# A change to a kernel

A Trainium2 kernel in Tile. Each change is traced through the code before it is run; then its result is given, and at the end why.

## The inputs

From the reference program:

~~~python
D_MODEL = 1024
BATCH = 1
SEQ = 256
DEPTH = 2
N_MIXERS = 4
ALPHA = (2 * DEPTH) ** 0.25
BETA = (8 * DEPTH) ** -0.25
LN_EPS = 1e-5
ML_HEADS = 4
ML_DV = D_MODEL // ML_HEADS
ML_DK = ML_DV // 2
ML_CHUNK = 64
ML_IN = 2 * ML_HEADS * ML_DK + 2 * D_MODEL + 4 * ML_HEADS
GLA_HEADS = 4
GLA_DK = D_MODEL // 2 // GLA_HEADS
GLA_DV = D_MODEL // GLA_HEADS
GLA_RANK = 16
GLA_TAU = 16.0
GLA_CHUNK = 32
GLA_IN = 2 * GLA_HEADS * GLA_DK + 2 * D_MODEL + 2 * GLA_RANK
LRU_WIDTH = D_MODEL
LRU_BLOCKS = 4
LRU_BW = LRU_WIDTH // LRU_BLOCKS
CONV_WIDTH = 4
LRU_C = 8.0
LRU_IN = 2 * LRU_WIDTH
MLA_HEADS = 8
MLA_NOPE = 128
MLA_ROPE = 64
MLA_DV = 128
MLA_Q_RANK = 384
MLA_KV_RANK = 256
MLA_IN = MLA_Q_RANK + MLA_KV_RANK + MLA_ROPE
ROPE_THETA = 10000.0
Q_BLOCK = 128
N_EXPERTS = 16
EXPERT_FF = 1024
CAPACITY_FACTOR = 2
N_MLSTM = (DEPTH - 0 + N_MIXERS - 1) // N_MIXERS
N_GLA = (DEPTH - 1 + N_MIXERS - 1) // N_MIXERS
N_LRU = (DEPTH - 2 + N_MIXERS - 1) // N_MIXERS
HEAD_DIM = 64
def setup_inputs(seed=0):
    out = dict(first_inputs(seed))
    for name, value in second_inputs(seed + 1).items():
        if name != "x":
            out[name + "_2"] = value
    for name, value in third_inputs(seed + 2).items():
        if name != "x":
            out[name + "_3"] = value
    return out
def setup_inputs(seed=0):
    import zlib
    import numpy as np
    out = dict(_drawn_inputs(seed))
    spreads = {}
    factors = {'mlstm_norm_g': 3.41,
     'gla_norm_g': 3.893,
     'l0_norm_g_2': 4.005,
     'l0_nsa_gate_b_2': 5.298,
     'l0_cmp_pe_k_2': 8.0,
     'mem_norm_g_2': 8.0,
     'pool_scale_3': 2.822,
     'c_w_in_3': 5.794,
     'c_w_out_3': 5.714,
     'rel_bias_3': 8.0,
     'final_norm_3': 2.789}
    for name, (base, spread) in spreads.items():
        noise = np.random.default_rng([zlib.crc32(name.encode()), seed]).standard_normal(out[name].shape)
        drawn = base * np.exp(spread * noise) if base else spread * noise
        out[name] = jnp.asarray(drawn.astype(out[name].dtype))
    for name, factor in factors.items():
        out[name] = (out[name] * factor).astype(out[name].dtype)
    return out
~~~

## The kernel

This version passes the check below. Parts that the changes do not touch are left out, as marked.

~~~python
import math
from contextlib import ExitStack
import numpy as np
import concourse.bass as bass
import concourse.tile as tile
from concourse import mybir
from concourse._compat import with_exitstack
import concourse._compat as _compat
def _quiet(msg, *args, **kwargs):
    kwargs.pop("level", None)
_compat.warn_once_per_call_stack = _quiet
_compat.log.warn_once_per_call_stack = _quiet
# ... lines 13 to 21 left out
OP = mybir.AluOpType
AX = mybir.AxisListType
PSUM = bass.MemoryType.PSUM
D = 1024
T = 256
P = 128
NT = 2
ALPHA = 4.0 ** 0.25
NEG = -1.0e30
def _consts():
# ... lines 32 to 48 left out
    wl = np.zeros((P, 2, 6, 2, 64), np.float32)
    pm = np.zeros((P, 7, P), np.float32)
    u, x = i[:, None], i[None, :]
    for l in range(7):
# ... lines 53 to 55 left out
        if l < 6:
            wl[:, 0, l, 0] = ((u >= m) & (u <= x))[:, odd]
            wl[:, 0, l, 1] = ((u > x) & (u < m))[:, ~odd]
            wl[:, 1, l, 0] = ((u >= x) & (u < m))[:, ~odd]
            wl[:, 1, l, 1] = ((u >= m) & (u < x))[:, odd]
        pm[:, l] = (u // (2 * w) == x // (2 * w)) & (u // w != x // w)
    c["c_gla"] = wl.reshape(P, 2, 6, P)
# ... lines 63 to 95 left out
class Net:
    def __init__(self, ctx, tc, a):
# ... lines 98 to 106 left out
        self.ps = pool("ps", 8, space=PSUM)
# ... lines 108 to 111 left out
        self.ident = self.const.tile([P, P], F32, name="ident")
        nc.scalar.dma_start(self.ident, a["c_ident"])
# ... lines 114 to 116 left out
        nc.vector.tensor_copy(self.identb, self.ident)
# ... lines 118 to 124 left out
    def plan(self, *jobs):
        for w, kt, c0, n in jobs:
            nk = max(d for d in range(1, kt + 1) if kt % d == 0 and d * n <= 2048)
            m = max(d for d in range(1, nk + 1) if nk % d == 0 and d * n <= 1024)
            for r0 in range(0, kt, nk):
# ... lines 130 to 135 left out
    def ahead(self):
        nc = self.nc
        while self.done < min(self.use + LOOK, self.limit):
# ... lines 139 to 144 left out
            h = self.split_p.tile([P, 1024], F32R, tag="wh", name="wh")
            l = self.split_p.tile([P, 1024], F32R, tag="wl", name="wl")
# ... lines 147 to 152 left out
    def piece(self, n):
        self.ahead()
        m, h, l, n_ = self.ready.pop(self.use)
        assert n_ == n, (n_, n)
        self.use += 1
        self.ahead()
        return m, h, l
    def back(self, *gens):
        self.bg.extend(gens)
    def pump(self, n=1):
        for _ in range(n):
            while self.bg:
                try:
                    next(self.bg[0])
                    break
                except StopIteration:
                    self.bg.pop(0)
    def drain(self):
        while self.bg:
            self.pump()
    def bank(self, shape, dt=F32):
        return self.ps.tile(shape, dt, tag="ps", name="ps")
    def dense(self, xT, kt, n, evac):
        nc = self.nc
        xh, xl = xT
        ps = [self.bank([P, 512])[:, :n] for _ in range(NT)]
        k0 = 0
        while k0 < kt:
            m, wh, wl = self.piece(n)
            for k in range(m):
                kk = k0 + k
                for t in range(NT):
                    s = slice(t * P, (t + 1) * P)
                    nc.tensor.matmul(ps[t], xh[:, kk, s], wh[:, k], start=kk == 0, stop=False)
                    nc.tensor.matmul(ps[t], xh[:, kk, s], wl[:, k], start=False, stop=False)
                    nc.tensor.matmul(ps[t], xl[:, kk, s], wh[:, k], start=False, stop=kk == kt - 1)
            k0 += m
            if k0 == kt:
                for t in range(NT):
                    evac(t, ps[t])
            yield
    def dense_T(self, xT, kt, n, evac):
        nc = self.nc
        xh, xl = xT
        nt = n // P
        ps = [self.bank([P, 2, T]) for _ in range(0, nt, 2)]
        k0 = 0
        while k0 < kt:
            m, wh, wl = self.piece(n)
            for k in range(m):
                kk = k0 + k
                for j in range(nt):
                    o, s = ps[j // 2][:, j % 2], slice(j * P, (j + 1) * P)
                    kw = dict(skip_group_check=True)
                    nc.tensor.matmul(o, wh[:, k, s], xh[:, kk], start=kk == 0 and j % 2 == 0, stop=False, **kw)
                    nc.tensor.matmul(o, wh[:, k, s], xl[:, kk], start=False, stop=False, **kw)
                    nc.tensor.matmul(o, wl[:, k, s], xh[:, kk], start=False, stop=kk == kt - 1, **kw)
            k0 += m
            if k0 == kt:
# ... lines 212 to 217 stand in the diff
        nc = self.nc
        yh, yl = yT
        j = 0
        while j < nk:
            m, wh, wl = self.piece(D)
            for k in range(m):
                first, last = o["k"] == 0, o["k"] == o["kt"] - 1
                for t in range(NT):
                    s = slice(t * P, (t + 1) * P)
                    for c in range(2):
                        cs = slice(c * 512, (c + 1) * 512)
                        for wt, y, f, l in ((wh, yh, first, False), (wl, yh, False, False), (wh, yl, False, last)):
                            nc.tensor.matmul(o["ps"][t][c], y[:, j + k, s], wt[:, k, cs], start=f, stop=l)
                o["k"] += 1
            j += m
            yield
    def out_end(self, o, xs, ys):
        nc, x = self.nc, self.x
        for c in range(2):
            for t in range(NT):
                s = slice(c * 512, (c + 1) * 512)
                if ys == 1.0:
                    nc.vector.scalar_tensor_tensor(x[:, t, s], x[:, t, s], xs, o["ps"][t][c], op0=OP.mult, op1=OP.add)
                else:
                    nc.vector.scalar_tensor_tensor(x[:, t, s], o["ps"][t][c], ys, x[:, t, s], op0=OP.mult, op1=OP.add)
    def bcast(self, ap, n, tag="bc"):
        t = self.bc.tile([P, n], F32, tag=tag, name=tag)
        self.nc.gpsimd.dma_start(t, bass.AP(tensor=ap.tensor, offset=ap.offset, ap=[[0, P], [1, n]]))
        return t
    def rsqrt(self, v, shape, eps, scale=1.0, pool=None):
        nc = self.nc
        pool = pool or self.sm
        s, y, q = (pool.tile(shape, F32, tag=f"rs_{n}", name=f"rs_{n}") for n in "syq")
        nc.vector.tensor_scalar(s, v, scale, eps, op0=OP.mult, op1=OP.add)
        yi, si = y.bitcast(I32), s.bitcast(I32)
        nc.vector.tensor_scalar(yi, si, 1, None, op0=OP.logical_shift_right)
        nc.vector.tensor_scalar(yi, yi, -1, 1597463007, op0=OP.mult, op1=OP.add)
        for _ in range(3):
            nc.vector.tensor_tensor(q, y, y, op=OP.mult)
            nc.vector.scalar_tensor_tensor(q, q, -0.5, s, op0=OP.mult, op1=OP.mult)
            nc.vector.scalar_tensor_tensor(y, q, 1.5, y, op0=OP.add, op1=OP.mult)
        return y
    def xT_tiles(self):
        return tuple(self.xtp.tile([P, 8, T], F32R, tag=t, name=t) for t in ("xTh", "xTl"))
    def yT_tiles(self, pool, kt, bufs=2):
        return tuple(pool.tile([P, kt, T], F32R, tag=t, name=t, bufs=bufs) for t in ("yTh", "yTl"))
    def to_T(self, src, w, dst, gain=None):
        nc = self.nc
        h, l = dst
        for j in range(0, w // P, 2):
            pt = self.bank([P, 2, T])
            for i in range(2):
                for t in range(NT):
                    nc.tensor.transpose(pt[:, i, t * P:(t + 1) * P], src[:, t, (j + i) * P:(j + i + 1) * P], self.ident)
            if gain is None:
                nc.scalar.activation(h[:, j:j + 2], pt, AF.Copy)
                nc.vector.tensor_tensor(l[:, j:j + 2], pt, h[:, j:j + 2], op=OP.subtract)
            else:
                for i in range(2):
                    g = gain[:, j + i:j + i + 1]
                    nc.scalar.activation(h[:, j + i], pt[:, i], AF.Copy, scale=g)
                    nc.vector.scalar_tensor_tensor(l[:, j + i], pt[:, i], g, h[:, j + i], op0=OP.mult, op1=OP.subtract)
    def stats(self, xs, c, out_mv):
        nc = self.nc
        st = self.sm.tile([P, 2, 6], F32, tag="st6", name="st6")
        w = xs.shape[-1] // c
        for i in range(c):
            nc.vector.bn_stats(st[:, i], xs[:, i * w:(i + 1) * w])
        nc.vector.bn_aggr(out_mv, st[:, :c])
    def layer_norm(self, g, b):
        nc, x = self.nc, self.x
        for t in range(NT):
            mv = self.sm.tile([P, 2], F32, tag="ln_mv", name="ln_mv")
            self.stats(x[:, t], 2, mv)
            r = self.rsqrt(mv[:, 1:], [P, 1], 1e-5)
            nmr = self.sm.tile([P, 1], F32, tag="ln_nmr", name="ln_nmr")
            nc.vector.scalar_tensor_tensor(nmr, mv[:, :1], -1.0, r, op0=OP.mult, op1=OP.mult)
            for c in range(2):
                s = slice(c * 512, (c + 1) * 512)
                nc.scalar.activation(x[:, t, s], x[:, t, s], AF.Identity, bias=nmr, scale=r)
                nc.vector.tensor_tensor(x[:, t, s], x[:, t, s], g[:, s], op=OP.mult)
                nc.vector.tensor_tensor(x[:, t, s], x[:, t, s], b[:, s], op=OP.add)
    def log_sigmoid(self, out, f, e):
        nc = self.nc
        nc.scalar.activation(e, f, AF.Abs)
        nc.scalar.activation(e, e, AF.Exp, scale=-1.0)
        nc.scalar.activation(e, e, AF.Ln, bias=1.0)
        nc.vector.scalar_tensor_tensor(out, f, 0.0, e, op0=OP.min, op1=OP.subtract)
    def mlstm_plan(self):
        w, wo = self.a["mlstm_w_in"][0], self.a["mlstm_w_out"][0]
        self.plan((w, 8, 3072, 16), *((w, 8, c, 512) for c in (512, 0, 1024, 1536, 2048, 2560)), (wo, 8, 0, D),
                  (self.a["moe_router"][0], 8, 0, 16))
    def mlstm(self):
        nc, a, x = self.nc, self.a, self.x
        H, DK, DV = 4, 128, 256
        tri = self.tri
        with self.tc.tile_pool(name="ml", bufs=1) as po, self.tc.tile_pool(name="ml2", bufs=2) as p2:
            sel = po.tile([4, 4, P], F32, name="sel")
            nc.scalar.dma_start(sel, a["c_sel"])
            gb = po.tile([P, 16], F32, name="gb")
            ap = a["mlstm_gate_b"]
            nc.scalar.dma_start(gb, bass.AP(tensor=ap.tensor, offset=ap.offset, ap=[[0, P], [1, 16]]))
            ng = self.bcast(a["mlstm_norm_g"], D)
# ... lines 321 to 328 stand in the diff
            sg = po.tile([P, NT, D], F32, name="sg")
            def ev_v(c):
                return lambda t, ps: nc.scalar.activation(v[:, t, c * 512:(c + 1) * 512], ps, AF.Copy)
            def ev_o(c):
                s = slice(c * 512, (c + 1) * 512)
                def ev(t, ps):
# ... lines 335 to 346 stand in the diff
            self.pump(1)
            pb = self.bank([P, NT, 2, H])
            for d in range(2):
                for t in range(NT):
                    far = t == 1 - d
                    nc.tensor.matmul(pb[:, t, d], tri[:, d], lf[:, t, d], start=True, stop=not far)
                    if far:
                        nc.tensor.matmul(pb[:, t, d], tri[:, 2], lf[:, 1 - t, d], start=False, stop=True)
            nc.vector.tensor_copy(B, pb)
            av = po.tile([P, NT, 2, H], F32, name="av")
            nc.vector.tensor_tensor(av, gt[:, :, :, 0, :], B, op=OP.subtract)
            self.pump(1)
            pa = self.bank([4, 2, T])
            for d in range(2):
                for t in range(NT):
                    nc.tensor.transpose(pa[:, d, t * P:(t + 1) * P], av[:, t, d], self.ident)
            mm = [po.tile([4, 2, 384], F32, name=f"mm{i}") for i in range(2)]
            for i in range(2):
                nc.gpsimd.memset(mm[i], 0.0)
            nc.vector.tensor_scalar(mm[0][:, 0, 128:], pa[:, 0], 0.0, None, op0=OP.max)
            nc.vector.tensor_scalar(mm[0][:, 1, :256], pa[:, 1], 0.0, None, op0=OP.max)
            for i in range(8):
                s, o, n = mm[i % 2], mm[1 - i % 2], 1 << i
                nc.vector.tensor_tensor(o[:, 0, 128:], s[:, 0, 128:], s[:, 0, 128 - n:384 - n], op=OP.max)
                nc.vector.tensor_tensor(o[:, 1, :256], s[:, 1, :256], s[:, 1, n:256 + n], op=OP.max)
                if i % 3 == 2:
                    self.pump(1)
            M = [mm[0][:, 0, 128:], mm[0][:, 1, :256]]
            self.pump(2)
            pm = self.bank([P, NT, 2, H])
            for d in range(2):
                for t in range(NT):
                    nc.tensor.transpose(pm[:, t, d], M[d][:, t * P:(t + 1) * P], self.ident[:4, :4])
            lim = po.tile([P, NT, 2, H], F32, name="lim")
            nc.vector.tensor_tensor(lim, pm, B, op=OP.add)
            nc.scalar.activation(lim, lim, AF.Exp, scale=-1.0)
            self.pump(1)
            W = [po.tile([P, 2, 384], F32, name=f"W{h}") for h in range(H)]
            for h in range(H):
                pe = [self.bank([P, 384]) for _ in range(2)]
                for t in range(NT):
                    o, r = (pe[0][:, :256], M[0]) if t == 0 else (pe[0][:, 256:], M[0][:, 128:])
                    nc.tensor.matmul(o, sel[:, h], r, start=True, stop=False)
                    nc.tensor.matmul(o[:, :P], self.identb, self.negb[:, 0], start=False, stop=True)
                for t in range(NT):
                    o, r = (pe[1][:, :128], M[1][:, :128]) if t == 0 else (pe[1][:, 128:], M[1])
                    nc.tensor.matmul(o, sel[:, h], r, start=True, stop=False)
                    nc.tensor.matmul(o[:, -P:], self.identb, self.negb[:, 1], start=False, stop=True)
                E = p2.tile([P, 2, 384], F32, tag="E", name="E")
                nc.scalar.activation(E[:, 0, :256], pe[0][:, :256], AF.Exp, bias=av[:, 0, 0, h:h + 1])
                nc.scalar.activation(E[:, 0, 256:], pe[0][:, 256:], AF.Exp, bias=av[:, 1, 0, h:h + 1])
                nc.scalar.activation(E[:, 1, :128], pe[1][:, :128], AF.Exp, bias=av[:, 0, 1, h:h + 1])
                nc.scalar.activation(E[:, 1, 128:], pe[1][:, 128:], AF.Exp, bias=av[:, 1, 1, h:h + 1])
                pS = self.bank([P, NT, T])
                for t in range(NT):
                    nc.tensor.matmul(pS[:, t], kT[:, h, t * P:(t + 1) * P], qT[:, h], start=True, stop=True)
# ... lines 403 to 409 left out
            for h in range(H):
# ... lines 411 to 421 left out
                            nc.tensor.matmul(pd[:, t, d:d + 1], wt, tri[:, 2, :1], start=i == 0, stop=i == len(pp) - 1)
                rd = p2.tile([P, NT, 2], F32, tag="rd", name="rd")
                nc.scalar.activation(rd, pd, AF.Abs)
                nc.vector.tensor_tensor(rd, rd, lim[:, :, :, h], op=OP.max)
                nc.vector.reciprocal(rd, rd)
                for t in range(NT):
                    hs = hh[:, t, h * DV:(h + 1) * DV]
                    nc.scalar.activation(hs, pn[t][:, 0], AF.Copy, scale=rd[:, t, :1])
                    nc.vector.scalar_tensor_tensor(hs, pn[t][:, 1], rd[:, t, 1:], hs, op0=OP.mult, op1=OP.add)
                    self.stats(hs, 1, mv[:, t, h])
                self.pump(2)
            self.drain()
            self.heads_out(po, hh, mv, sg, H, DV)
            self.layer_norm(*self.ln_gb(0, 0))
    def ln_gb(self, i, j):
        return self.bcast(self.a["ln_g"][i, j], D), self.bcast(self.a["ln_b"][i, j], D)
    def heads_out(self, po, hh, mv, sg, H, DV):
        nc = self.nc
        r = self.rsqrt(mv[:, :, :, 1], [P, NT, H], 1e-5)
        op = self.out_begin(8)
        full = self.xT_tiles()
        for h in range(H + 1):
            if h < H:
                s = slice(h * DV, (h + 1) * DV)
                for t in range(NT):
                    nc.vector.tensor_scalar(hh[:, t, s], hh[:, t, s], mv[:, t, h, :1], r[:, t, h:h + 1],
                                            op0=OP.subtract, op1=OP.mult)
                    nc.vector.tensor_tensor(hh[:, t, s], hh[:, t, s], sg[:, t, s], op=OP.mult)
                yT = tuple(q[:, 2 * h:2 * h + 2] for q in full)
                self.to_T(hh[:, :, s], DV, yT)
                self.back(self.out_feed(op, yT, 2))
            if h:
                self.pump(2)
        self.drain()
        self.out_end(op, ALPHA, 1.0)
    def gla_plan(self):
        w, wo = self.a["gla_w_in"][0], self.a["gla_w_out"][0]
        self.plan((w, 8, 3072, 32), *((w, 8, c, 512) for c in (512, 0, 1024, 1536, 2048, 2560)), (wo, 8, 0, D),
                  (self.a["moe_router"][1], 8, 0, 16))
    def gla(self):
        nc, a, x = self.nc, self.a, self.x
        H, DK, DV = 4, 128, 256
        with self.tc.tile_pool(name="gl", bufs=1) as po, self.tc.tile_pool(name="gl2", bufs=2) as p2:
            wl = po.tile([P, 2, 6, P], F32R, name="wl")
            nc.gpsimd.dma_start(wl, a["c_gla"])
            wt = po.tile([P, 6, P], F32R, name="wt")
            nc.gpsimd.dma_start(wt, a["c_glatop"])
            pair = po.tile([P, 7, P], mybir.dt.uint8, name="pair")
            nc.gpsimd.dma_start(pair, a["c_pair"])
            sg = po.tile([P, NT, D], F32, name="sg")
            gw = sg[:32, 0].rearrange("p (d n) -> p d n", d=2)
            nc.gpsimd.memset(gw, 0.0)
            nc.gpsimd.dma_start(gw[:16, 0], a["gla_gate_w"][0, 0])
            nc.gpsimd.dma_start(gw[16:, 1], a["gla_gate_w"][0, 1])
            gb = self.bcast(a["gla_gate_b"], 1024)
# ... lines 477 to 483 stand in the diff
            def ev_v(c):
                return lambda t, ps: nc.scalar.activation(v[:, t, c * 512:(c + 1) * 512], ps, AF.Copy)
            def ev_o(c):
                s = slice(c * 512, (c + 1) * 512)
                def ev(t, ps):
# ... lines 489 to 505 stand in the diff
            e = p2.tile([P, 16 * P], F32, tag="qk", name="e").rearrange("p (t d n) -> p t d n", t=NT, d=2)
            for t in range(NT):
                for d in range(2):
                    pl = self.bank([P, 512])
                    nc.tensor.matmul(pl, glT[:, t * P:(t + 1) * P], gw[:, d], start=True, stop=True)
                    nc.vector.tensor_tensor(f[:, t, d], pl, gb[:, d * 512:(d + 1) * 512], op=OP.add)
            nc.scalar.activation(e, f, AF.Abs)
            nc.scalar.activation(e, e, AF.Exp, scale=-1.0)
            self.pump(1)
            nc.scalar.activation(e, e, AF.Ln, bias=1.0)
            self.pump(1)
            for t in range(NT):
                nc.vector.scalar_tensor_tensor(f[:, t], f[:, t], 0.0, e[:, t], op0=OP.min, op1=OP.subtract)
                nc.scalar.activation(la[0][:, t], f[:, t], AF.Copy)
                nc.vector.tensor_tensor(la[1][:, t], f[:, t], la[0][:, t], op=OP.subtract)
                self.pump(2)
            hx = po.tile([P, NT, D], F32, tag="hx", name="hx")
            mv = po.tile([P, NT, H, 2], F32, name="mv")
            def decays(h, t):
                qk = p2.tile([P, 16, P], F32, tag="qk", name="qk")
                hs = slice(h * DK, (h + 1) * DK)
                kw = dict(skip_group_check=True)
                for b in range(4):
                    px = self.bank([P, 4, P])
                    flat = px.rearrange("p a b -> p (a b)")
                    first = True
                    if b < 3:
                        for l in (2 * b, 2 * b + 1):
                            w = 64 >> l
                            for d in range(2):
                                off = (l % 2) * 256 + (w if d == 0 else 0)
                                step = 128 - w if d == 0 else 128 + w
                                o = bass.AP(tensor=flat.tensor, offset=flat.offset + off,
                                            ap=[flat.ap[0], [step, 2], [2 * w, 64 // w], [1, w]])
                                for s in la:
                                    nc.tensor.matmul(o, s[:, t, d, hs], wl[:, d, l], start=first, stop=s is la[1], **kw)
                                    first = False
                    else:
                        dq, dk, iq, ik = ((1, 0, 0, 1), (0, 1, 2, 3))[t]
                        for j, d, i in ((0, 0, 4), (0, 1, 5), (1, dq, iq), (2, dk, ik)):
                            for s in la:
                                nc.tensor.matmul(px[:, j], s[:, t, d, hs], wt[:, i], start=first, stop=s is la[1], **kw)
                                first = False
                    n = 4 if b < 3 else 3
                    nc.scalar.activation(qk[:, 4 * b:4 * b + n], px[:, :n], AF.Exp, scale=1.0 / 16)
                q_, k_ = qT[:, h, t * P:(t + 1) * P], kT[:, h, t * P:(t + 1) * P]
                mul = lambda eng, o, y, n: eng.tensor_tensor(o, o, y[:, None, :].to_broadcast([P, n, P]), op=OP.mult)
                mul(nc.vector, qk[:, 0:12:2], q_, 6)
                mul(nc.gpsimd, qk[:, 1:12:2], k_, 6)
                mul(nc.vector, qk[:, 12:14], q_, 2)
                mul(nc.gpsimd, qk[:, 14:15], k_, 1)
                return qk
            def scores(h, t, qk, S):
                s = slice(t * P, (t + 1) * P)
                p0, p1 = self.bank([P, 4, P]), self.bank([P, 4, P])
                nc.tensor.matmul(p1[:, 3], kT[:, h, s], qT[:, h, s], start=True, stop=True)
# ... lines 562 to 599 left out
    def moe(self, i, mem=False):
        nc, a, x = self.nc, self.a, self.x
        E, CAP, EX = 16, 32, 3
        with self.tc.tile_pool(name="moe", bufs=1) as po, self.tc.tile_pool(name="moex", bufs=EX) as px, \
# ... lines 604 to 608 left out
            steps = [(g, name, k0, nk) for g in range(4) for name in ("moe_w_gate", "moe_w_up", "moe_w_down")
                     for k0, nk in ((0, 2), (2, 2), (4, 2), (6, 1), (7, 1))]
            count = [0]
            def load(g, name, k0, nk):
                out = []
                for e in range(4):
# ... lines 615 to 619 left out
                    else:
                        tag = "wh" if k0 == 6 else "wl"
                        r = self.split_p.tile([P, 1024], F32, tag=tag, name=tag)
                    rv = r.rearrange("p (k n) -> p k n", k=nk)
                    nc.sync.dma_start(rv, a[name][i, 4 * g + e].rearrange("(p k) n -> p k n", k=8)[:, k0:k0 + nk])
# ... lines 625 to 634 left out
            for _ in self.dense(xT, 8, E, ev_r):
# ... lines 636 to 640 left out
            for t in range(NT):
                nc.tensor.transpose(pa[:, t * P:(t + 1) * P], aff[:, t], self.ident)
            at = [po.tile([E, T], F32, name=f"at{j}") for j in range(3)]
            nc.vector.tensor_copy(at[0], pa)
            xh, xl = self.xT_tiles()
            for t in range(NT):
                xv = x[:, t].rearrange("p (m k) -> p k m", k=8)
                h_, l_ = (q[:, 4 * t:4 * t + 4].rearrange("p a (b m) -> p (a b) m", m=P) for q in (xh, xl))
# ... lines 649 to 660 left out
            for t in range(NT):
                nc.tensor.transpose(pm[:, t], mT[:, t * P:(t + 1) * P], self.ident[:E, :E])
# ... lines 663 to 672 left out
            for t in range(NT):
                nc.vector.tensor_tensor(Pm[:, t], slot[:, t, :, None].to_broadcast([P, E, CAP]),
                                        slots[:, None, :].to_broadcast([P, E, CAP]), op=OP.is_equal)
            xin = po.tile([P, 8, E * CAP], F32, name="xin")
            for k in range(8):
                pg = self.bank([P, 512])
                j = 0
                for t in range(NT):
                    for s in (xh, xl):
                        xs = s[:, 4 * t + k // 2, (k % 2) * P:(k % 2 + 1) * P]
                        nc.tensor.matmul(pg, xs, Pm[:, t].rearrange("p e c -> p (e c)"), start=j == 0, stop=j == 3)
                        j += 1
                if k % 2:
                    nc.vector.tensor_copy(xin[:, k], pg)
                else:
                    nc.scalar.activation(xin[:, k], pg, AF.Copy)
# ... lines 689 to 691 left out
            def late():
                for g in range(0, 4, 2):
                    pt = self.bank([P, 2, T])
                    for gg in range(2):
                        for t in range(NT):
                            nc.tensor.transpose(pt[:, gg, t * P:(t + 1) * P], Pf[:, t, g + gg], self.ident)
# ... lines 698 to 704 left out
                nc.vector.tensor_reduce(gv, gvt, axis=AX.X, op=OP.add)
# ... lines 706 to 711 left out
            def expert_mm(lhs):
                ps = [self.bank([P, 512]) for _ in range(2)]
                for _ in range(5):
                    g, name, k0, nk = next(it)
                    ws = load(g, name, k0, nk)
                    if g:
                        self.pump(1)
                    for k in range(nk):
                        for c in range(2):
                            for e in range(4):
                                kk = k0 + k
                                nc.tensor.matmul(ps[c][32 * e:32 * e + 32], lhs(kk, e), ws[e][:, k, c * 512:(c + 1) * 512],
                                                 start=kk == 0, stop=kk == 7, tile_position=(0, 32 * e))
                return ps
            for g in range(4):
                hsb = p2.tile([P, 1024], F32, tag="hsb", name="hsb", bufs=1)
                lhs_in = lambda k, e: xin[:, k, (4 * g + e) * 32:(4 * g + e + 1) * 32]
                pg = expert_mm(lhs_in)
                for c in range(2):
                    nc.scalar.activation(hsb[:, c * 512:(c + 1) * 512], pg[c], AF.Silu)
# ... lines 732 to 737 left out
                for k in range(0, 8, 4):
                    pt = self.bank([P, 4, P])
                    for kk in range(4):
                        nc.tensor.transpose(pt[:, kk], hv[:, k + kk], self.ident)
# ... lines 742 to 760 left out
            for t in range(NT):
                for c in range(2):
                    s = slice(c * 512, (c + 1) * 512)
                    nc.vector.scalar_tensor_tensor(x[:, t, s], x[:, t, s], ALPHA, py[t][c], op0=OP.mult, op1=OP.add)
# ... lines 765 to 767 left out
    def sin_cos(self, p, ang, shape, name):
# ... lines 769 to 773 left out
        for nm, shift in (("cos", 0.25), ("sin", 0.0)):
            k = p.tile(shape, F32, tag="sc_k", name="sc_k")
            o = self.const.tile(shape, F32, name=f"{name}_{nm}")
            nc.vector.tensor_scalar(k, ang, 1.0 / two_pi, shift, op0=OP.mult, op1=OP.add)
            nc.vector.tensor_scalar(k, k, 12582912.0, None, op0=OP.add)
            nc.vector.tensor_scalar(k, k, -12582912.0, None, op0=OP.add)
            nc.vector.scalar_tensor_tensor(o, k, -c1, ang, op0=OP.mult, op1=OP.add)
            nc.vector.scalar_tensor_tensor(o, k, -c2, o, op0=OP.mult, op1=OP.add)
            nc.vector.scalar_tensor_tensor(o, k, -c3, o, op0=OP.mult, op1=OP.add)
            if shift:
                nc.vector.tensor_scalar(o, o, math.pi / 2, None, op0=OP.add)
# ... lines 785 to 794 left out
    def rstd(self, src, p, scale=1.0):
# ... lines 796 to 799 left out
        nc.vector.tensor_tensor(ss, s2[:, :, 0], s2[:, :, 1], op=OP.add)
# ... lines 801 to 803 left out
    def prep(self):
        nc, a = self.nc, self.a
        with self.tc.tile_pool(name="prep", bufs=1) as p:
# ... lines 807 to 819 left out
            nc.tensor.transpose(pt, rows, self.ident[:80, :80])
# ... lines 821 to 849 left out
    def mem(self):
# ... lines 851 to 859 left out
        for i in range(2):
# ... lines 861 to 863 left out
            self.back(self.dense_T(mT, 8, 256, lambda j, ps, k=k: nc.scalar.activation(k[:, j:j + 2], ps, AF.Copy)),
                      self.dense(mT, 8, 256, lambda t, ps, v=v: nc.vector.tensor_copy(v[:, t], ps)))
    def pre(self, i, p):
        xT = self.xT_tiles()
        self.to_T(self.x, D, xT, gain=self.gains[:, i])
        return xT, self.rstd(self.x, p)
    def spread(self, r, p):
# ... lines 871 to 873 left out
        for t in range(NT):
            nc.vector.tensor_scalar(dg[:, t], self.ident, r[:, t:t + 1], None, op0=OP.mult)
# ... lines 876 to 879 left out
    def later(self, fn):
        fn()
        yield
# ... lines 883 to 885 left out
    def attend(self, p2, n, q_of, k_of, v_of, done, causal=True, mask=None, bias=None):
# ... lines 887 to 898 left out
        def scores(i):
# ... lines 900 to 904 left out
            if mask is not None:
                nc.tensor.matmul(ps, self.identb, mask(t)[:, None, :].to_broadcast([P, m, wd]), start=False, stop=True, **kw)
            elif causal:
                nc.tensor.matmul(ps[:, :, wd - P:], self.identb, self.negb[:, 1][:, None, :].to_broadcast([P, m, P]),
# ... lines 909 to 912 left out
            for j, h in enumerate(hs):
                o, src, sc = pr[:, j * wd:(j + 1) * wd], ps[:, j], 1.0
                if bias is not None:
                    nc.vector.tensor_tensor_reduce(out=o, in0=ps[:, j], in1=bias(h, t, wd), scale=-1.0, scalar=3.0e38,
                                                   op0=OP.add, op1=OP.min, accum_out=mx[t][:, h:h + 1])
# ... lines 918 to 920 left out
        def turn(i):
# ... lines 922 to 925 left out
            for j in range(nb):
                nc.tensor.transpose(pt[:, j], pr[:, j * P:(j + 1) * P], self.ident)
# ... lines 928 to 942 left out
        for i in range(len(groups) + 2):
# ... lines 944 to 947 left out
            yield
# ... lines 949 to 955 left out
    def even(self):
        nc, a = self.nc, self.a
        with self.tc.tile_pool(name="ev", bufs=1) as po, self.tc.tile_pool(name="ev2", bufs=2) as p2:
            gb = po.tile([P, 24], F32, name="gb")
            ap = a["l0_nsa_gate_b_2"]
            nc.gpsimd.dma_start(gb, bass.AP(tensor=ap.tensor, offset=ap.offset, ap=[[0, P], [1, 24]]))
# ... lines 962 to 982 left out
            def rot(dst, ps, t, nh):
# ... lines 984 to 986 left out
                cb = cos[:, t][:, None, None, :].to_broadcast([P, nh, 2, 32])
                sb = sin[:, t][:, None, :].to_broadcast([P, nh, 32])
# ... lines 989 to 992 left out
                nc.gpsimd.tensor_tensor(o[:, :, 1], o[:, :, 1], tm[:, :, 1], op=OP.add)
            def turned(o, src, scale=1.0):
                nt = o.shape[1]
                for j in range(0, nt, 2):
                    pt = self.bank([P, 2, T])
                    for i in range(2):
                        for t in range(NT):
                            nc.tensor.transpose(pt[:, i, t * P:(t + 1) * P], src(t, j + i), self.ident)
                    nc.scalar.activation(o[:, j:j + 2], pt, AF.Copy, scale=scale)
            def rotated():
                tmp = p2.tile([P, NT, 512], F32, tag="rq", name="rq")
                return tmp, self.dense(xT, 8, 512, lambda t, ps: rot(tmp[:, t], ps, t, 8))
# ... lines 1005 to 1021 left out
            def ev2(t, ps):
                dup(1, t, ps[:, :128])
                nc.scalar.activation(nvw[:, t], ps[:, 128:256], AF.Copy, scale=r[:, t:t + 1])
                nc.vector.scalar_tensor_tensor(gates[:, t], ps[:, 256:280], r[:, t:t + 1], gb, op0=OP.mult, op1=OP.add)
# ... lines 1026 to 1034 left out
            self.back(self.dense(xT, 8, 512, ev1), g_nq, self.dense(xT, 8, 280, ev2))
# ... lines 1036 to 1039 left out
            for j, nm in enumerate("kv"):
                nc.tensor.transpose(pp[:, j], pe[nm].rearrange("l g d -> l (g d)"), self.ident[:32, :32])
# ... lines 1042 to 1065 left out
            nc.vector.tensor_scalar(gates, gates, 1.0, None, op0=OP.add)
# ... lines 1067 to 1074 left out
            self.back(g_mq, g_mk, turn_later(mqT, mq_, 0.125),
                      self.dense(xT, 8, 512, lambda t, ps: nc.scalar.activation(mv[:, t], ps, AF.Copy, scale=r[:, t:t + 1])),
                      turn_later(mkT, mk_), self.dense(xT, 8, 512, ev_e),
                      self.dense(xT, 8, 512, ev_z(0, 512)), self.dense(xT, 8, 512, ev_z(512, 512)))
# ... lines 1079 to 1087 left out
            nc.vector.tensor_copy(hv, hid[1][:, None, :].to_broadcast([P, 4, 16]))
# ... lines 1089 to 1095 left out
            nc.vector.tensor_tensor(vcb, bd[:, :, None].to_broadcast([P, 8, 64]), pv[:, None, :].to_broadcast([P, 8, 64]), op=OP.mult)
# ... lines 1097 to 1099 left out
            def compressed():
# ... lines 1101 to 1106 left out
                cb = lambda j, n=8: cm[:, j][:, :, None, :].to_broadcast([P, NT, n, 16])
                for i in range(2):
                    nc.vector.tensor_tensor(sc[:, :, i::2], cb(0, 4), ps[i], op=OP.add)
                mx = po.tile([P, NT, 8], F32, name="cmx")
                nc.vector.tensor_reduce(mx, sc, axis=AX.X, op=OP.max)
                nc.vector.tensor_tensor(sc, sc, mx[:, :, :, None].to_broadcast([P, NT, 8, 16]), op=OP.subtract)
                nc.scalar.activation(sc, sc, AF.Exp)
                nc.vector.tensor_tensor(sc, sc, cb(1), op=OP.mult)
                nc.vector.tensor_reduce(mx, sc, axis=AX.X, op=OP.add)
# ... lines 1116 to 1118 left out
                yield
                pt = self.bank([P, NT, P])
                for t in range(NT):
                    nc.tensor.transpose(pt[:, t], sc[:, t].rearrange("p h n -> p (h n)"), self.ident)
                pcT = po.tile([P, NT, P], F32, name="pcT")
                nc.vector.tensor_copy(pcT, pt)
                yield
                for t in range(NT):
                    pc = self.bank([P, 8, 64])
                    nc.tensor.matmul(pc, pcT[:, t], vcb, start=True, stop=True)
                    nc.vector.tensor_tensor(yv[:, t, :8], pc, mx[:, t, :, None].to_broadcast([P, 8, 64]), op=OP.mult)
            def part(br):
                def done(t, ps, rc):
                    nc.vector.tensor_tensor(rc, rc, gates[:, t, 8 + 8 * br:16 + 8 * br], op=OP.mult)
                    tm = p2.tile([P, 512], F32, tag="rot", name="ot").rearrange("p (h d) -> p h d", d=64)
                    nc.vector.tensor_tensor(tm, ps, rc[:, :, None].to_broadcast([P, 8, 64]), op=OP.mult)
                    nc.gpsimd.tensor_tensor(yv[:, t, :8], yv[:, t, :8], tm, op=OP.add)
                return done
            def whole(y0, n):
                return lambda t, ps, rc: nc.vector.tensor_tensor(yv[:, t, y0:y0 + n], ps,
                                                                 rc[:, :, None].to_broadcast([P, n, 64]), op=OP.mult)
# ... lines 1140 to 1156 left out
            for k in range(0, 10, 2):
# ... lines 1158 to 1160 left out
                self.back(self.out_feed(op, yT, 2))
# ... lines 1162 to 1170 left out
    def odd(self):
        nc, a = self.nc, self.a
        H, DV = 4, 512
        with self.tc.tile_pool(name="od", bufs=1) as po, self.tc.tile_pool(name="od2", bufs=2) as p2:
# ... lines 1175 to 1188 left out
            def turn_eq():
                pt = self.bank([P, 2, T])
                for i in range(2):
                    for t in range(NT):
                        nc.tensor.transpose(pt[:, i, t * P:(t + 1) * P], eq[:, t, i * P:(i + 1) * P], self.ident)
                nc.scalar.activation(eqT, pt, AF.Copy)
            qk = [po.tile([P, 8, T], F32, tag=f"rqk{i}", name=f"rqk{i}") for i in range(2)]
            cb = cos[:, None, :].to_broadcast([P, 2, T])
            def ev_rot(i, c):
                def ev(j, ps):
# ... lines 1199 to 1204 left out
                    nc.gpsimd.tensor_tensor(o[:, 1], o[:, 1], tm[:, 1], op=OP.add)
# ... lines 1206 to 1209 left out
            def g_v(h):
                return self.dense(xT, 8, DV, lambda t, ps: nc.scalar.activation(v[h % 2][:, t], ps, AF.Copy, scale=r[:, t:t + 1]))
            def g_z(h):
                return self.dense(xT, 8, DV, lambda t, ps: nc.scalar.activation(sz[h % 2][:, t], ps, AF.Silu, scale=r[:, t:t + 1]))
# ... lines 1214 to 1245 left out
            def done(t, ps, rc):
                o = ym[:, t].rearrange("p (h d) -> p h d", d=64)
                nc.vector.tensor_tensor(o, ps, rc[:, :, None].to_broadcast([P, 4, 64]), op=OP.mult)
# ... lines 1249 to 1251 left out
            self.back(self.dense(xT, 8, 512, ev_e), *(self.dense_T(xT, 8, 512, ev_rot(i, c)) for c in range(2) for i in range(2)))
# ... lines 1253 to 1261 left out
            self.back(g_v(0), g_z(0))
# ... lines 1263 to 1268 left out
            for h in range(H):
# ... lines 1270 to 1272 left out
                if h < 3:
                    self.back(g_v(h + 1))
# ... lines 1275 to 1277 left out
                    self.back(g_z(h + 1))
# ... lines 1279 to 1281 left out
                    self.back(self.out_feed(op, yT, 4))
# ... lines 1283 to 1285 left out
            self.back(self.out_feed(op, yTm, 2))
            self.pump(1)
            yT = turn(3)
            self.back(self.out_feed(op, yT, 4))
# ... lines 1290 to 1301 left out
    def pre_final(self, p):
        nc, x = self.nc, self.x
        g = self.bcast(self.a["final_norm_g_2"], D)
        xT = self.xT_tiles()
        self.to_T(x, D, xT, gain=self.gains[:, 10])
# ... lines 1307 to 1314 left out
        nc.vector.tensor_tensor(ss, s2[:, :, 0], s2[:, :, 1], op=OP.add)
# ... lines 1316 to 1318 left out
    def ffn(self, which, layer):
        nc = self.nc
        with self.tc.tile_pool(name="ff", bufs=1) as po, self.tc.tile_pool(name="ff2", bufs=2) as p2:
# ... lines 1322 to 1325 left out
            def ev_g(g, m):
                return lambda t, ps: nc.scalar.activation(g[:, t, :m], ps, AF.Silu, scale=r[:, t:t + 1])
# ... lines 1328 to 1336 left out
            for i, (c, m) in enumerate(self.FF):
                g = p2.tile([P, NT, 512], F32, tag="g", name="g")
                self.back(self.dense(xT, 8, m, ev_g(g, m)))
# ... lines 1340 to 1342 left out
                self.back(self.dense(xT, 8, m, ev_u(g, m)))
                self.drain()
                if prev:
                    if op is None:
                        op = self.out_begin(2816 // P)
                    self.back(self.out_feed(op, hT, prev[1] // P))
                    if i == last:
                        self.pump(2)
                        hT = turn(g, m)
                        self.back(self.out_feed(op, hT, m // P))
# ... lines 1353 to 1358 left out
    def mix(self):
        nc, a = self.nc, self.a
        TAPS_POOL = tuple(range(3, 31, 3))
        with self.tc.tile_pool(name="mx", bufs=1) as po, self.tc.tile_pool(name="mx2", bufs=2) as p2:
# ... lines 1363 to 1372 left out
            Rb = R[:, None, :].to_broadcast([P, 2, T])
            pc = self.bank([P, 4, 40])
            for c in range(4):
                nc.tensor.transpose(pc[:, c, :35], cw_r[:, c * P:(c + 1) * P], self.ident[:35, :35])
# ... lines 1377 to 1391 left out
            self.back(self.dense_T(xT, 8, 256, ev_gate(0)), self.dense_T(xT, 8, 256, ev_val(0)),
                      self.dense_T(xT, 8, 256, ev_gate(2)), self.dense_T(xT, 8, 256, ev_val(2)),
                      self.dense(xT, 8, 512, lambda t, ps: nc.scalar.activation(up[:, t], ps, AF.Copy, scale=r[:, t:t + 1])))
# ... lines 1395 to 1397 left out
            def conv(c0):
# ... lines 1399 to 1406 left out
                for i, k in enumerate(TAPS_POOL[1:]):
                    tp = p2.tile([P, 2, T], F32, tag="tap", name="tap")
                    product(tp, k)
                    nc.gpsimd.tensor_tensor(o2[:, cs], o2[:, cs], tp, op=OP.add)
                    for kk in dve[i * len(dve) // n:(i + 1) * len(dve) // n]:
                        for c in (c0, c0 + 1):
                            nc.vector.scalar_tensor_tensor(o[:, c], z[:, c, 2 + kk:2 + kk + T], cw[:, c, kk:kk + 1], o[:, c],
                                                           op0=OP.mult, op1=OP.add)
                    yield
# ... lines 1416 to 1436 left out
            self.back(self.out_feed(op, yT, 4))
# ... lines 1438 to 1440 left out
            nc.vector.tensor_tensor(o, o, o2, op=OP.add)
# ... lines 1442 to 1448 left out
            nc.vector.tensor_tensor(o, o, mu[:, None, :].to_broadcast([P, 4, T]), op=OP.subtract)
# ... lines 1450 to 1461 left out
            self.back(self.out_feed(op, tuple(q[:, 4:] for q in yT), 4))
# ... lines 1463 to 1468 left out
    def dsa(self):
        nc, a = self.nc, self.a
        with self.tc.tile_pool(name="ds", bufs=1) as po, self.tc.tile_pool(name="ds2", bufs=2) as p2:
# ... lines 1472 to 1494 left out
            def ev_T(dst, c, s):
                sb = s[:, None, :].to_broadcast([P, 2, T])
                return lambda j, ps: nc.vector.tensor_tensor(dst[:, c + j:c + j + 2], ps, sb, op=OP.mult)
            def qkv(c):
                return (self.dense_T(xT, 8, 512, ev_T(qT, 4 * c, Rq)), self.dense_T(xT, 8, 512, ev_T(kT, 4 * c, R)),
                        self.dense(xT, 8, 512, lambda t, ps: nc.scalar.activation(v[:, t, c * 512:(c + 1) * 512], ps, AF.Copy,
                                                                                  scale=r[:, t:t + 1])))
            self.back(self.dense(xT, 8, 72, ev_k), self.dense_T(xT, 8, 512, ev_T(qiT, 0, R)), *qkv(0), *qkv(1))
            self.pump(3)
            pk = self.bank([P, T])
            for t in range(NT):
                nc.tensor.transpose(pk[:, t * P:(t + 1) * P], kd[:, t].rearrange("p a d -> p (a d)"), self.ident)
# ... lines 1507 to 1509 left out
            def indexer():
                sc = []
                for t in range(NT):
# ... lines 1513 to 1517 left out
                    for b in range(0, 4, per):
# ... lines 1519 to 1523 left out
                        for p in range(2):
                            rl = p2.tile([P, 512], F32, tag="rl", name="rl")[:, :per * wd].rearrange("p (a n) -> p a n", a=per)
                            nc.scalar.activation(rl, pr[p], AF.Relu)
                            for i in range(per):
# ... lines 1528 to 1531 left out
                                else:
                                    nc.vector.scalar_tensor_tensor(s0, rl[:, i], wc, s0, op0=OP.mult, op1=OP.add)
                        yield
                    nc.vector.tensor_tensor(s0, s0, neg256[:, T - wd:], op=OP.add)
                for i in range(8):
# ... lines 1537 to 1540 left out
                    yield
# ... lines 1542 to 1549 left out
            def att(c):
                def done(t, ps, rc):
                    nc.vector.tensor_tensor(y[c][:, t].rearrange("p (h d) -> p h d", d=64), ps,
                                            rc[:, :, None].to_broadcast([P, 8, 64]), op=OP.mult)
# ... lines 1554 to 1565 left out
            self.back(self.out_feed(op, yT, 4))
# ... lines 1567 to 1570 left out
            self.back(self.out_feed(op, yT, 4))
# ... lines 1572 to 1623 left out
~~~

## The check

Each version is built for the chip and then run in the instruction-level simulator with its race detector on. The run must end, and the outputs must be finite and agree with the reference within bounds. A version can fail by a data race, a semaphore race, a deadlock, NaN or inf, wrong values, a read of memory that it has not written, or a refusal by the build. The simulator fills memory that was never written with NaN and refuses most reads of bytes that still belong to an earlier tile. Tile gives a tile its slot at its first write; tiles of one tag take their slots in the order in which the code first writes them, while other ready work may be reordered; a deadlock over slots is found when the kernel is built.

## Change 1, to the kernel above

~~~diff
--- before.py
+++ after.py
@@ -212,6 +212,22 @@
                 for j in range(0, nt, 2):
                     evac(j, ps[j // 2][:, :min(2, nt - j)])
             yield
+    def dense_S(self, xT, kt, n, evac):
+        nc = self.nc
+        xh, xl = xT
+        ps = self.bank([n, T])
+        k0 = 0
+        while k0 < kt:
+            m, wh, wl = self.piece(n)
+            for k in range(m):
+                kk = k0 + k
+                nc.tensor.matmul(ps, wh[:, k], xh[:, kk], start=kk == 0, stop=False)
+                nc.tensor.matmul(ps, wh[:, k], xl[:, kk], start=False, stop=False)
+                nc.tensor.matmul(ps, wl[:, k], xh[:, kk], start=False, stop=kk == kt - 1)
+            k0 += m
+            if k0 == kt:
+                evac(ps)
+            yield
     def out_begin(self, kt):
         return dict(kt=kt, ps=[[self.bank([P, 512]) for _ in range(2)] for _ in range(NT)], k=0)
     def out_feed(self, o, yT, nk):
@@ -321,8 +337,7 @@
             xT = self.xT_tiles()
             self.to_T(x, D, xT)
             gt = po.tile([P, NT, 2, 2, H], F32, name="gt")
-            def ev_g(t, ps):
-                nc.vector.tensor_tensor(gt[:, t].rearrange("p a b c -> p (a b c)"), ps, gb, op=OP.add)
+            gT = po.tile([16, T], F32, name="gT")
             qT = po.tile([P, H, T], F32, name="qT")
             kT = po.tile([P, H, T], F32, name="kT")
             v = po.tile([P, NT, D], F32, name="v")
@@ -335,12 +350,16 @@
                     nc.scalar.activation(sg[:, t, s], ps, AF.Sigmoid)
                     nc.gpsimd.tensor_tensor(sg[:, t, s], sg[:, t, s], ng[:, s], op=OP.mult)
                 return ev
-            self.back(self.dense(xT, 8, 16, ev_g),
+            self.back(self.dense_S(xT, 8, 16, lambda ps: nc.vector.tensor_copy(gT, ps)),
                       self.dense_T(xT, 8, 512, lambda j, ps: nc.vector.tensor_copy(kT[:, j:j + 2], ps)),
                       self.dense_T(xT, 8, 512, lambda j, ps: nc.scalar.activation(qT[:, j:j + 2], ps, AF.Copy, scale=DK ** -0.5)),
                       self.dense(xT, 8, 512, ev_v(0)), self.dense(xT, 8, 512, ev_v(1)),
                       self.dense(xT, 8, 512, ev_o(0)), self.dense(xT, 8, 512, ev_o(1)))
             self.pump(2)
+            pg = self.bank([P, NT, 16])
+            for t in range(NT):
+                nc.tensor.transpose(pg[:, t], gT[:, t * P:(t + 1) * P], self.ident[:16, :16])
+            nc.vector.tensor_tensor(gt.rearrange("p t a b c -> p t (a b c)"), pg, gb[:, None, :].to_broadcast([P, NT, 16]), op=OP.add)
             lf = po.tile([P, NT, 2, H], F32, name="lf")
             B = po.tile([P, NT, 2, H], F32, name="B")
             self.log_sigmoid(lf, gt[:, :, :, 1, :], B)
@@ -477,7 +496,7 @@
             ng = self.bcast(a["gla_norm_g"], D)
             xT = self.xT_tiles()
             self.to_T(x, D, xT)
-            glr = po.tile([P, NT, 32], F32, name="glr")
+            glT = po.tile([32, T], F32, name="glT")
             qT = po.tile([P, H, T], F32, name="qT")
             kT = po.tile([P, H, T], F32, name="kT")
             v = po.tile([P, NT, D], F32, name="v")
@@ -489,17 +508,12 @@
                     nc.scalar.activation(sg[:, t, s], ps, AF.Silu)
                     nc.gpsimd.tensor_tensor(sg[:, t, s], sg[:, t, s], ng[:, s], op=OP.mult)
                 return ev
-            self.back(self.dense(xT, 8, 32, lambda t, ps: nc.vector.tensor_copy(glr[:, t], ps)),
+            self.back(self.dense_S(xT, 8, 32, lambda ps: nc.vector.tensor_copy(glT, ps)),
                       self.dense_T(xT, 8, 512, lambda j, ps: nc.vector.tensor_copy(kT[:, j:j + 2], ps)),
                       self.dense_T(xT, 8, 512, lambda j, ps: nc.scalar.activation(qT[:, j:j + 2], ps, AF.Copy, scale=DK ** -0.5)),
                       self.dense(xT, 8, 512, ev_v(0)), self.dense(xT, 8, 512, ev_v(1)),
                       self.dense(xT, 8, 512, ev_o(0)), self.dense(xT, 8, 512, ev_o(1)))
             self.pump(2)
-            pg = self.bank([32, T])
-            for t in range(NT):
-                nc.tensor.transpose(pg[:, t * P:(t + 1) * P], glr[:, t], self.ident)
-            glT = po.tile([32, T], F32, name="glT")
-            nc.vector.tensor_copy(glT, pg)
             self.pump(1)
             la = [po.tile([P, NT, 2, 512], F32R, name=f"la{i}") for i in range(2)]
             f = po.tile([P, NT, 2, 512], F32, tag="hx", name="f")
~~~

### Trace

**Step 1. Inventory.**
- Hunk 1 adds `dense_S`. It takes one bank `[n, T]` of tag `ps`, reads pieces `wh`/`wl` and activations `xh`/`xl`, and makes one call `evac(ps)`.
- Hunk 2 (mlstm) drops `ev_g` and adds `gT` `[16, T]` in `po`.
- Hunk 3 (mlstm) feeds the gate projection through `dense_S` into `gT`. It then takes a bank `pg` `[P, NT, 16]`, issues two transposes, and adds `gb` to write `gt`.
- Hunk 4 (gla) drops `glr` and declares `glT` `[32, T]` earlier.
- Hunk 5 (gla) uses `dense_S` straight into `glT`, and removes the bank `pg`, its two transposes and its copy.

**Step 2. Shapes inside `dense_S`.** For n=16, `plan` computes nk as the largest divisor of 8 with d·16 ≤ 2048, so nk = 8. Then m with d·16 ≤ 1024 is 8. There is one piece and the `while` loop makes one trip. For n=32, 8·32 = 256, so again nk = m = 8. `piece(n)` asserts `n_ == n`. The plan's first entries are `(w, 8, 3072, 16)` and `(w, 8, 3072, 32)`, and `dense_S` is first in both `back` calls, so the consumption order is unchanged.

`wh[:, k]` is `[128, n]` and is stationary. `xh[:, kk]` is `[128, 256]` and is moving. The matmul computes `lhsT.T @ rhs`, so the output is `[n, 256]`, which matches `ps`. The contraction is over 128 partitions on both sides. `dense_T` already has these operands in these roles, with 128 stationary columns; here there are 16 or 32. Both operands are F32R and the output is F32, 1024 bytes per partition, inside one 2 KiB bank.

**Step 3. Accumulation flags.** Does the group start and end once?
- k=0: the `wh`·`xh` matmul has start=True; the next two have start=False, and stop is `0 == 7`, False.
- k=4: all three accumulate.
- k=7: the third has stop=True.

That is 24 matmuls over the same `[n, 256]` region. The Trainium skill's PSUM page says the first matmul's flag clears the bits of the whole bank over the quadrants written, and later ones add where the bit is set. For n=16 the bits of partitions 16..31 are also set with stale data, but `tensor_copy(gT, ps)` reads only partitions 0..15. A later user of that bank in this code opens with its own start, and no other group shares the bank while `ps` is live. The suspicion of stale accumulation ends there.

**Step 4. Are the products complete?** The old `dense` summed xh·wh, xh·wl and xl·wh. The new lines sum wh·xh, wh·xl and wl·xh. These are the same three terms transposed, so row c of `gT` is gate channel c over tokens.

**Step 5. Does `gT` have a writer before its first read?** `pump(2)`: the first `next` runs the whole of `dense_S`. `m` = 8, `k0` = 8 equals `kt`, `evac(ps)` writes all 16 × 256 of `gT`, then it yields. The second call gets StopIteration, pops it, and runs the first trip of the kT `dense_T`. Could the queue hold older work in front? The replaced code read `gt` at this same point after one `dense` trip, so the position of the first generator carried the same need. Any earlier `back` calls lie in unseen lines. As printed, the write is traced before the transposes and Tile orders the pair by access history. PSUM access by the copy is on VectorE, which may read PSUM.

**Step 6. The new transposes.** Input `gT[:, t*P:(t+1)*P]` is `[16, 128]`, the identity is `self.ident[:16, :16]`, and the output `pg[:, t]` is `[128, 16]`. t=0 fills columns 0..15 of the bank and t=1 fills 16..31. All are F32, so the 2-byte pairing rule does not apply. Does the second transpose's clearing of bits harm the first? It clears bits, not data, and nothing accumulates onto `pg`. Both tokens' values survive.

**Step 7. The bias add.** `gt.rearrange("p t a b c -> p t (a b c)")` gives `[P, 2, 16]`, since 2·2·4 = 16 and the three inner dims are contiguous. `pg` is `[P, 2, 16]`. `gb[:, None, :].to_broadcast([P, NT, 16])` repeats the row over t. The old code added channel for channel with the same grouping `(a b c)`, so channel order holds. One input is in PSUM and one in SBUF, within VectorE's limit of one PSUM tensor input. `gb` is filled by `nc.scalar.dma_start` in the lines above. `gt` is wholly written before `log_sigmoid` reads `gt[:, :, :, 1, :]`.

**Step 8. PSUM slots.** The order of first writes is `ps` of `dense_S`, two banks of the kT `dense_T`, `pg`, then the next generator trips and `pb`. Can `pg` wait on something behind it? Counted from `dense_S`, it is the fourth bank, of eight. The `dense_S` bank is released by the copy to `gT`, and `pg` by the add. Neither depends on later pumps. The old `dense` held two banks where one plus a short `pg` now stand, so the peak around `pb` does not grow. In gla a bank is removed. No cycle appears.

**Step 9. gla.** `glT` is declared before the lambda that writes it and stays `[32, T]` F32. One trip of `dense_S` writes all 32 rows during `pump(2)`. The first read is `nc.tensor.matmul(pl, glT[:, t * P:(t + 1) * P], gw[:, d], ...)`, with K=32 on both sides, since `gw` is `sg[:32, 0]`. The rows are in channel order: the removed transposes produced the same rows from `glr`. `gw` borrows `sg`, and the `ev_o` writes come at later pumps in the unchanged order. The removed copy and transposes have no other reader in the printed lines.

**Step 10. Space and names.** mlstm gains 1 KiB per partition and gla loses 256 bytes. The growth is small and the full total cannot be formed. `gT` has a tag of its own among the printed tiles of `po`.

**Step 11. Weighing.** No fault was found. The riskiest new access is the transposes' read of `gT`, closed by `if k0 == kt: evac(ps)` firing on the single trip inside `pump(2)`. Next is the 16-row PSUM output, closed by the copy reading only those rows. The forecast is that the version passes; what doubt remains sits in the left-out lines and the SBUF total.

Verdict before the run: it passes the check (chance of passing: 91 in 100).

### Result

The version passed the check.

## Why change 1 passed

A near version read memory that it had not written, or went out of bounds:

~~~text
RuntimeError: Attempt to read data for sbuf tensor qT_2997 (id: 466) accessed memory that's potentially conflicting with
  - xin_1384 (line 689, id: 175)
~~~

From that version to this one:

~~~diff
--- before.py
+++ after.py
@@ -515,4 +515,5 @@
                       self.dense(xT, 8, 512, ev_o(0)), self.dense(xT, 8, 512, ev_o(1)))
             self.pump(2)
+            self.pump(1)
             la = [po.tile([P, NT, 2, 512], F32R, name=f"la{i}") for i in range(2)]
             f = po.tile([P, NT, 2, 512], F32, tag="hx", name="f")
~~~

One place easily broken is the pump budget in `gla`. `pump` advances one generator trip per count. `plan` gives the 512-column weights m = 2, so each `dense_T` needs four trips and writes `kT` or `qT` only when `k0 == kt`. `dense_S` for 32 columns takes one trip, as the old `dense` did. `qT` is therefore written on trip 1 + 4 + 4 = 9.

The printed pumps before `def decays` are `self.pump(2)`, `self.pump(1)`, `self.pump(1)`, `self.pump(1)` and `self.pump(2)` twice: nine. The last one completes `qT`, with none to spare.

The near version lacks the `self.pump(1)` before `la`, so eight trips leave `qT` one short. The multiply by `q_` in `decays` is then likely the refused read: the message names `qT_2997`, whose bytes still belonged to `xin_1384`. The first call of `decays` is left out.

Tile orders reads against writes already traced; it cannot supply a write that the code emits later. That rule follows from the code's generators and the language's dependency tracking; the message confirms it. Hunk 5 deletes the lines between the two pumps but keeps both. The values hold because `dense_S` forms the same three products transposed.

On a chip. No chip run of this version is shown, and a pass in the simulator leaves that open.

The trace in hindsight. The forecast was right. Steps 2, 4, 5 and 9 decided it: one piece, the same three products, `gT` and `glT` written inside `pump(2)`. Recounted: 24 matmuls, 1 KiB gained in mlstm, 256 bytes lost in gla.

The trace followed the new buffers but never counted the trips that later readers of `qT` need, so the zero-slack budget went unnoticed. Step 5 left earlier `back` calls to unseen lines, and step 10 left the space total open; the pass settles both for the build and the simulator.

To carry over. When a change swaps a background generator or edits lines beside `pump` calls, count the trips up to each buffer's final evacuation against the pumps before its first read, including buffers whose own lines did not change.
